# A change to a kernel

A Trainium2 kernel in raw Bass. Each change is traced through the code before it is run; then its result is given, and at the end why.

## The inputs

From the reference program:

~~~python
D_MODEL = 1024
BATCH = 1
SEQ = 1024
DEPTH = 2
DEC_BATCH = 8
DEC_SEQ = 1
PAST_LEN = 512
PAGE_SIZE = 128
N_A = DEPTH // 2
N_B = DEPTH - N_A
N_HEADS = 16
HEAD_DIM = D_MODEL // N_HEADS
CONV_W = 3
D_FF = -(-8 * D_MODEL // (3 * 256)) * 256
Q_BLOCK = 128
ALPHA = (2 * DEPTH) ** 0.25
BETA = (8 * DEPTH) ** -0.25
LN_EPS = 1e-5
ATTN_SCALE = HEAD_DIM ** -0.5
FORGET_BIAS = 3.0
kernel_name = "yoco_shortconv_fox_decoder_step"
_drawn_inputs = setup_inputs
def setup_inputs(seed: int = 0) -> dict:
    key = jax.random.key(seed)
    ks = jax.random.split(key, 20)
    n_pages = PAST_LEN // PAGE_SIZE
    n_used = DEC_BATCH * n_pages
    n_pool = (5 * n_used + 3) // 4
    def nrm(k, shape, s):
        return jax.random.normal(k, shape, jnp.float32) * s
    page_table = jax.random.permutation(ks[0], n_pool)[:n_used].reshape(DEC_BATCH, n_pages).astype(jnp.int32)
    d_inv = D_MODEL ** -0.5
    return {
        "x_prompt": nrm(ks[1], (BATCH, SEQ, D_MODEL), 1.0),
        "x_sample": nrm(ks[2], (DEC_BATCH, DEC_SEQ, D_MODEL), 1.0),
        "cache_k": nrm(ks[3], (n_pool, PAGE_SIZE, N_HEADS, HEAD_DIM), 1.0),
        "cache_v": nrm(ks[4], (n_pool, PAGE_SIZE, N_HEADS, HEAD_DIM), 1.0),
        "cache_logf": jax.nn.log_sigmoid(FORGET_BIAS + nrm(ks[5], (n_pool, PAGE_SIZE, N_HEADS), 1.0)),
        "state_conv": nrm(ks[6], (N_A, DEC_BATCH, CONV_W - 1, D_MODEL), 1.0),
        "page_table": page_table,
        "a_w_in": nrm(ks[7], (N_A, D_MODEL, 3 * D_MODEL), d_inv),
        "a_conv_w": nrm(ks[8], (N_A, CONV_W, D_MODEL), CONV_W ** -0.5),
        "a_w_out": nrm(ks[9], (N_A, D_MODEL, D_MODEL), BETA * d_inv),
        "b_w_q": nrm(ks[10], (N_B, D_MODEL, D_MODEL), d_inv),
        "b_w_o": nrm(ks[11], (N_B, D_MODEL, D_MODEL), BETA * d_inv),
        "kv_w": nrm(ks[12], (D_MODEL, 2 * D_MODEL), d_inv),
        "f_w": nrm(ks[13], (D_MODEL, N_HEADS), d_inv),
        "f_b": FORGET_BIAS + nrm(ks[14], (N_HEADS,), 0.1),
        "ffn_w_gu": nrm(ks[15], (DEPTH, D_MODEL, 2 * D_FF), d_inv),
        "ffn_w_down": nrm(ks[16], (DEPTH, D_FF, D_MODEL), BETA * D_FF ** -0.5),
        "ln_g": 1.0 + nrm(ks[17], (DEPTH, 2, D_MODEL), 0.02),
        "ln_b": nrm(ks[18], (DEPTH, 2, D_MODEL), 0.02),
    }
def setup_inputs(seed=0):
    import zlib
    import numpy as np
    out = dict(_drawn_inputs(seed))
    spreads = {}
    factors = {'cache_logf': 3.489}
    for name, (base, spread) in spreads.items():
        noise = np.random.default_rng([zlib.crc32(name.encode()), seed]).standard_normal(out[name].shape)
        drawn = base * np.exp(spread * noise) if base else spread * noise
        out[name] = __import__('jax').numpy.asarray(drawn.astype(out[name].dtype))
    for name, factor in factors.items():
        out[name] = (out[name] * factor).astype(out[name].dtype)
    return out
~~~

## The kernel

This version passes the check below. Parts that the changes do not touch are left out, as marked.

~~~python
from contextlib import ExitStack
import numpy as np
import concourse.bass as bass
from concourse import mybir
from concourse.alu_op_type import AluOpType as ALU
F32 = mybir.dt.float32
F32R = mybir.dt.float32r
BF16 = mybir.dt.bfloat16
I32 = mybir.dt.int32
ACT = mybir.ActivationFunctionType
AX = mybir.AxisListType.X
P = 128
D = 1024
KB = D // P
TP = 1024
# ... lines 16 to 19 left out
TB = TP // P
H = 16
DH = 64
# ... lines 23 to 31 left out
QSCALE = DH ** -0.5
# ... lines 33 to 45 left out
STEPS = TB // 2
PAIR = 2 * STEPS
# ... lines 48 to 61 left out
def f32(ap):
    return ap.bitcast(F32)
def build(nc, a):
    ctx = ExitStack()
    with ctx:
# ... lines 67 to 107 left out
        rs = ma.put("rs", [P, STEPS, 2], F32)
        ri = ma.put("ri", [P, STEPS, 2], F32)
        mx = ma.put("mx", [P, STEPS, 2], F32)
        nm = ma.put("nm", [P, STEPS, 2], F32)
# ... lines 112 to 120 left out
        one = ma.put("one", [P, P], F32)
# ... lines 122 to 171 left out
        qd = [aa.put(f"qd{e}", [P, TP], F32) for e in range(2)]
        kd = [aa.put(f"kd{e}", [P, TP], F32) for e in range(2)]
        vd = [aa.put(f"vd{e}", [P, TB, DH], F32) for e in range(2)]
        ncb = [aa.put(f"ncb{e}", [P, TP], F32) for e in range(2)]
        qa = [aa.put(f"qa{e}", [P, TP], F32R) for e in range(2)]
        kh = [aa.put(f"kh{e}", [P, TP], F32R) for e in range(2)]
        kl = [aa.put(f"kl{e}", [P, TP], F32R) for e in range(2)]
        vhl = [aa.put(f"vhl{e}", [P, TB, 2 * DH], F32R) for e in range(2)]
        ss = [aa.put(f"ss{j}", [P, 2, 2 * P * (j + 1)], F32) for j in range(STEPS)]
# ... lines 181 to 183 left out
        otmp = aa.put("otmp", [DH, 2, 2 * P], F32)
# ... lines 185 to 228 left out
        w_hi = sem("w_hi")
        w_lo = sem("w_lo")
# ... lines 231 to 238 left out
        bz_done = sem("bz_done")
        z_hi = sem("z_hi")
        crow_t = sem("crow_t")
        crow_done = sem("crow_done")
        stored = sem("stored")
        ln_sems = {k: sem(f"ln_{k}") for k in LN_COUNTS}
        ln = [Stage(ln_sems, {k: i * n for k, n in LN_COUNTS.items()}) for i in range(2 * DEPTH)]
        ffn_sems = {k: sem(f"ffn_{k}") for k in FFN_COUNTS}
        ffn = [Stage(ffn_sems, {k: l * n for k, n in FFN_COUNTS.items()}) for l in range(DEPTH)]
        orow_t = sem("orow_t")
        orow_a = sem("orow_a")
        orow_d = sem("orow_d")
        y_st = [sem(f"y_st{i}") for i in range(2)]
        kv = {k: sem(f"kv_{k}") for k in
              ("res", "v", "x", "vt", "kt", "vtok", "ktok", "st", "rowv", "rowk", "rowq", "f", "fa", "ft", "ftok",
# ... lines 254 to 260 stand in the diff
              ("lgd", "prod", "sc", "even", "qk", "qk2", "col", "tsc", "tlg", "sst", "slf", "soft", "exp", "pn",
               "pt", "pst", "pe", "o", "osum", "done")}
        kp_in = [sem(f"kp_in{g}") for g in range(PPB)]
        qb_in = [sem(f"qb_in{j}") for j in range(2)]
        vp_in = [sem(f"vp_in{j}") for j in range(2)]
        o_in = [sem(f"o_in{i}") for i in range(KB)]
        o_hi = sem("o_hi")
        o_lo = sem("o_lo")
        def apart(eng):
            eng.wait_ge(const_done, 1)
        def ffn_released(l, grp, r):
            st = f"ffn{l}"
            if r < 0:
                grp, r = grp - 1, r + 6
            if r in (2, 3):
# ... lines 276 to 280 left out
        def _(sp):
            def load(n, off, src, cols=None):
                s = off % WR
                if not (isinstance(n, int) and n < WR):
                    taken = n - WR + 1 if isinstance(n, int) else sp.to_reg(n - WR + 1)
                    apart(sp)
# ... lines 287 to 305 left out
            with sp.Fori(1, KB) as m:
# ... lines 307 to 313 left out
            def load_ffn(l):
# ... lines 315 to 325 left out
                with sp.Fori(1, FG) as grp:
# ... lines 327 to 334 left out
            def load_page(b, g, j):
                page = sp.value_load(pt[0:1, bass.ds(b * PPB + g, 1)], min_val=0, max_val=a["cache_k"].shape[0] - 1)
                used = sp.to_reg(PPB * b + g + 1) if not isinstance(b, int) else PPB * b + g + 1
                apart(sp)
# ... lines 339 to 353 left out
            with sp.Fori(0, KB // 2) as it:
# ... lines 355 to 361 left out
            with sp.Fori(KB // 2, KB - 1) as it:
# ... lines 363 to 367 left out
            def load_head(b, e):
                qsrc = q_t[bass.ds(b, 1), e * DH:(e + 1) * DH, 0:TP].rearrange("a p t -> (a p) t")
                ksrc = k_t[bass.ds(b, 1), e * DH:(e + 1) * DH, 0:TP].rearrange("a p t -> (a p) t")
                for half in range(2):
                    sp.dma_start(qd[e][half * DH:(half + 1) * DH, :], qsrc).then_inc(att_in[e], 16)
                    sp.dma_start(kd[e][half * DH:(half + 1) * DH, :], ksrc).then_inc(att_in[e], 16)
                sp.dma_start(vd[e][:, :, :], v_out[:, :, bass.ds(b * P + e * DH, DH)]).then_inc(att_in[e], 16)
# ... lines 375 to 381 left out
            def load_v_page(b, g):
                page = sp.value_load(pt[0:1, bass.ds(b * PPB + g, 1)], min_val=0, max_val=a["cache_v"].shape[0] - 1)
                used = sp.to_reg(PPB * b + g + 1)
                apart(sp)
                sp.wait_ge(sm["o"], used)
                sp.dma_start(vp[:, g % 2, :], v_page[bass.ds(page, 1), :, :].rearrange("a p d -> (a p) d")).then_inc(vp_in[g % 2], 16)
            sp.wait_ge(sm["pst"], 1)
            sp.wait_ge(sm["osum"], 1)
            for g in range(2):
                load_v_page(0, g)
            def store_head(b, e):
                apart(sp)
                sp.wait_ge(at["odone"], PAIR * b + STEPS * (e + 1) + 2)
                sp.dma_start(o_t[bass.ds(b, 1), e * DH:(e + 1) * DH, :].rearrange("a p t -> (a p) t"),
                             ost[e * DH:(e + 1) * DH, :]).then_inc(ost_st[e], 16)
# ... lines 397 to 407 stand in the diff
                        load_v_page(b, 2)
                        load_v_page(b, 3)
                store_head(b, 0)
                if not last:
                    load_v_page(b + 1, 0)
                    load_v_page(b + 1, 1)
                else:
                    sp.wait_ge(at["sdr"], 2 * PAIR * KB)
                    load_o(KB - 2)
                store_head(b, 1)
            def load_o(m):
# ... lines 419 to 425 stand in the diff
                sp.wait_ge(ost_st[e], 16 * KB)
            for m in range(KB - 2):
                load_o(m)
            heads(KB - 1, True)
            for e in range(2):
                sp.wait_ge(ost_st[e], 16 * KB + 16)
            load_o(KB - 1)
            for m in range(WR, KB):
                load(SLOTS["o"] + m, SLOTS["o"] + m, w_o[:, :, m * P:(m + 1) * P])
            load_ffn(1)
            for i in range(TB):
                sp.wait_ge(orow_a, i + 1)
                sp.wait_ge(orow_d, i + 1)
                sp.dma_start(y_out[:, i, :], yrow[:, i % 2, :]).then_inc(y_st[i % 2], 16)
            sp.wait_ge(orow_a, TB + 1)
# ... lines 441 to 446 left out
        def _(pool):
# ... lines 448 to 468 left out
            def low(n, off):
                s = off % WR
                pool.wait_ge(w_hi, n + 1)
                pool.tensor_tensor(wlo[:, s, :], wraw[:, s, :], f32(whi[:, s, :]), ALU.subtract).then_inc(w_lo, 1)
            for j in range(3):
                low(j, j)
            with pool.Fori(1, KB) as m:
# ... lines 476 to 500 left out
            def ln_low(i):
                s = ln[i]
                for c in range(NCH):
                    for m in range(KB):
                        j = c * KB + m
                        pool.wait_ge(*s.at("hi", j + 1))
                        pool.tensor_tensor(sl(xl[:, m, :], c), ln_y[:, j % 3, :], f32(sl(xh[:, m, :], c)),
                                           ALU.subtract).then_inc(s["lo"], 1)
            def ffn_low(l):
                n0 = SLOTS[f"ffn{l}"]
                low(n0 + 3, n0 + 3)
                with pool.Fori(1, FG) as grp:
# ... lines 513 to 527 left out
            def store_block(x_t, x, j, ready):
                apart(pool)
                pool.wait_ge(kv["x"], ready)
                pool.dma_start(x_t[bass.ds(x, 1), :, :].rearrange("a p t -> (a p) t"), stage[1 + j][:, :]).then_inc(kv[f"x{j}dma"], 16)
            def kvq_stores(it, keys, lows):
                x = 2 * it - (KB if keys else 0)
                blocks = [pool.to_reg(2 * it + j + 1) if not isinstance(it, int) else 2 * it + j + 1 for j in range(2)]
                v_ready = pool.to_reg(2 * it + 4) if not isinstance(it, int) else 2 * it + 4
                lows(0)
                lows(1)
                apart(pool)
# ... lines 539 to 543 left out
                for j in range(2):
                    if keys:
                        k_ready = pool.to_reg(2 * (x + j) + 4) if not isinstance(it, int) else 2 * (x + j) + 4
                        apart(pool)
                        pool.wait_ge(kv["ktok"], k_ready)
                        pool.dma_start(k_out[:, :, bass.ds((x + j) * P, P)], ktok[:, :, :]).then_inc(kv["kdma"], 16)
            with pool.Fori(0, KB // 2) as it:
                kvq_stores(it, False, lambda j: low(n0 + 3 * (it + 1) + j, n0 + j))
            pool.wait_ge(kv["rowq"], 1)
            pool.dma_start(q_new, stok[:, 2, :]).then_inc(kv["rowdma"], 16)
            pool.wait_ge(kv["f"], 9)
            pool.dma_start(negc, fr[:, 0:TP]).then_inc(kv["fdma"], 16)
            pool.wait_ge(kv["ftok"], 2)
            pool.dma_start(a["logf_prompt"].rearrange("b (i p) h -> p (b i) h", p=P), ftok[:, 0:TB, :]).then_inc(kv["fdma"], 16)
            pool.dma_start(a["logf_sample"].rearrange("b t h -> (b t) h"), ftok[0:NS, TB, :]).then_inc(kv["fdma"], 16)
            with pool.Fori(KB // 2, KB - 1) as it:
                kvq_stores(it, True, lambda j: low(n0 + 3 * (it + 1) + j, n0 + j))
            kvq_stores(KB - 1, True, lambda j: low(SLOTS["o"] + j, SLOTS["o"] + j))
            for k in ("rowv", "rowk"):
# ... lines 563 to 579 stand in the diff
        @block.scalar
        def _(act):
            def high(n, off, rel, r=None):
                s = off % WR
                use = (n - s) // WR + 1 if isinstance(n, int) else r
                act.wait_ge(w_loaded[s], 16 * use)
                if rel is not None:
                    act.wait_ge(*rel)
                act.activation(whi[:, s, :], wraw[:, s, :], ACT.Copy).then_inc(w_hi, 1)
            def use_of(n0, step, i, k):
                return (n0 + k - (n0 + k) % WR) // WR + (step // WR) * i + 1
            for m in range(KB):
                for j, (t0, t1) in enumerate(((0, 512), (512, TP), (TP, T))):
                    act.wait_ge(in_t, 3 * m + j + 1)
                    act.activation(xh[:, m, t0:t1], ps[:, 3 * (m % 2) + j, 0:t1 - t0], ACT.Copy).then_inc(in_hi, 1)
# ... lines 595 to 597 left out
            def conv_block(m):
                for c in range(NCH):
                    act.wait_ge(full[c], 3 * m + 1)
                    act.activation(sl(csb, c), ps[:, c, 0:CH], ACT.Copy).then_inc(free[c], 1)
                high(3 * m + 3, 0, (full[2], 3 * m + 1), r=m + 2)
                high(3 * m + 4, 1, (full[2], 3 * m + 2), r=m + 2)
                for c in range(NCH):
                    act.wait_ge(bz_done, 3 * m + c + 1)
                    act.activation(zh[:, bass.ds(m, 1), c * CH:(c + 1) * CH].rearrange("p a t -> p (a t)"),
                                   sl(bz, c), ACT.Copy).then_inc(z_hi, 1)
                high(3 * m + 5, 2, (full[2], 3 * m + 3), r=m + 2)
            with act.Fori(0, KB) as m:
# ... lines 610 to 618 left out
            def ln_finish(i, last=False):
# ... lines 620 to 623 left out
                for c in range(NCH):
                    act.wait_ge(*s.at("mean", c + 1))
                    act.activation(sl(ln_mu, c), ps[:, 3 + c, 0:CH], ACT.Copy).then_inc(s["mu"], 1)
# ... lines 627 to 634 left out
                for c in range(NCH):
                    for m in range(KB):
                        j = c * KB + m
                        act.wait_ge(*s.at("t", 2 * j + 2))
                        if last:
# ... lines 640 to 647 left out
                        act.activation(sl(xh[:, m, :], c), ln_y[:, j % 3, :], ACT.Copy).then_inc(s["hi"], 1)
# ... lines 649 to 659 left out
            def ffn_act(l):
# ... lines 661 to 667 left out
                def hidden(hc, slot):
                    for c in range(NCH):
                        act.wait_ge(*s.at("hid", hc + c + 1))
                        act.activation(sl(zh[:, slot, :], c), silu[:, c, :], ACT.Copy).then_inc(s["hi"], 1)
# ... lines 672 to 696 left out
                with act.Fori(0, (FG - 1) // 2) as i:
# ... lines 698 to 717 left out
            def take(g, dst, col, m, scale, done):
                for c in range(NCH):
                    act.wait_ge(full[c], g + 1)
                    act.activation(sl(dst, c), ps[:, c, 0:CH], ACT.Copy, scale=scale).then_inc(free[c], 1)
                act.wait_ge(free[NCH - 1], g + 1)
                act.activation(scol[:, col, bass.ds(m, 1), :].rearrange("p a t -> p (a t)"), dst[:, TP:T], ACT.Copy).then_inc(done, 1)
            def by_token(dst, bank, turned, copied, n):
                for half in range(2):
                    act.wait_ge(turned, n + half + 1)
                    act.activation(dst[:, 4 * half:4 * half + 4, :].rearrange("p a d -> p (a d)"),
                                   ps[:, bank + half, :], ACT.Copy).then_inc(copied, 1)
            def kvq(it, keys, nxt):
# ... lines 730 to 733 left out
                for j in range(2):
                    x = 2 * it + j - (KB if keys else 0)
                    if not (isinstance(it, int) and it == 0):
# ... lines 737 to 741 left out
                    if j == 0:
                        if not (isinstance(it, int) and it == 0):
                            act.wait_ge(kv["vdma"], 16 * it)
                        by_token(vtok, 3, kv["vt"], kv["vtok"], 2 * it + 2)
                for j in range(2):
                    if keys:
                        x = 2 * it + j - KB
                        if not (isinstance(x, int) and x == 0):
# ... lines 750 to 755 left out
            with act.Fori(1, KB // 2) as it:
                kvq(it, False, nxt_slots(it))
            act.wait_ge(kv["st"], 2)
            act.activation(stok[:, 2, :], ps[0:NS, 5:7, :].rearrange("p a d -> p (a d)"), ACT.Copy).then_inc(kv["rowq"], 1)
            kvq(KB // 2, True, nxt_slots(KB // 2))
            with act.Fori(KB // 2 + 1, KB - 1) as it:
                kvq(it, True, nxt_slots(it))
            kvq(KB - 1, True, nxt_slots(KB - 1))
            act.wait_ge(kv["st"], 4)
            act.activation(stok[:, 0, :], ps[0:NS, 3:5, :].rearrange("p a d -> p (a d)"), ACT.Copy).then_inc(kv["rowv"], 1)
            act.wait_ge(sm["tsc"], 1)
            act.activation(sst[:, 0:NPAST], ps[:, 4, :], ACT.Copy).then_inc(sm["sst"], 1)
            act.wait_ge(sm["soft"], 4)
            act.activation(sst[:, :], sst[:, :], ACT.Exp, bias=sml[:, 1:2], accum_out=sml[:, 2:3]).then_inc(sm["exp"], 1)
            act.wait_ge(sm["pt"], 1)
            act.activation(pst[:, :, :].rearrange("p a q -> p (a q)"), ps[:, 6, :], ACT.Copy).then_inc(sm["pst"], 1)
            def qk_high(b, e):
# ... lines 773 to 780 stand in the diff
                    act.wait_ge(at["ofull"], PAIR * (b - 1) + STEPS * (e + 1))
                act.activation(vhl[e][:, :, 0:DH], vd[e][:, :, :], ACT.Copy).then_inc(at["vhi"], 1)
            def exps(b, st, t):
                j = st % STEPS
                act.wait_ge(at["neg"], PAIR * b + st + 1)
                act.activation(ss[j][:, t, :], ss[j][:, t, :], ACT.Exp, bias=nm[:, j, t:t + 1],
                               accum_out=rs[:, j, t:t + 1]).then_inc(at["exp"], 1)
            def pt_high(b, st, g):
                tg = groups(st) + g
                act.wait_ge(at["tfull"], groups(PAIR) * b + tg + 1)
                act.activation(pth[:, st % 2, 2 * g:2 * g + 2, :].rearrange("p a q -> p (a q)"),
                               ps[:, 4 + tg % 2, :], ACT.Copy).then_inc(at["pthi"], 1)
            def o_half(b, st):
                act.wait_ge(at["ofull"], PAIR * b + st + 1)
                act.activation(otmp[:, st % 2, :], ps[DH:P, 6 + st % 2, 0:2 * P], ACT.Copy).then_inc(at["ohalf"], 1)
            def step(b, st, last=False):
                if st % PAIR == 0:
                    qk_high(b + st // PAIR, 1)
                if st == STEPS and not last:
                    qk_high(b + 1, 0)
                for g in range(STEPS):
                    if g < width(st):
                        pt_high(b, st, g)
                    if g < 2 and not (last and st + 2 >= PAIR):
# ... lines 805 to 807 left out
                if st == STEPS + 1 and not last:
# ... lines 809 to 819 left out
            with act.Fori(0, KB - 1) as b:
# ... lines 821 to 827 left out
            act.wait_ge(sm["done"], 1)
            for m in range(KB):
                act.wait_ge(o_in[m], 16)
                act.activation(zh[:, m, 0:TP], oraw[:, OSLOT[m], :], ACT.Copy).then_inc(o_hi, 1)
                act.activation(zh[:, m, TP:T], osm[:, m, :], ACT.Copy).then_inc(o_hi, 1)
# ... lines 833 to 837 left out
            ln_finish(3, last=True)
            for i in range(TB + 1):
# ... lines 840 to 843 left out
                act.activation(yrow[0:rows, i % 2, 512:D], ps[0:rows, 2 * (i % 2) + 1, :], ACT.Copy).then_inc(orow_a, 1)
        @block.vector
        def _(dve):
            for n, (s, credit) in enumerate(((ffn[0]["sum"], DBANKS), (at["ptlo"], 2), (at["odone"], 2),
# ... lines 848 to 854 left out
            for m in range(KB):
                for j, (t0, t1) in enumerate(((0, 512), (512, TP), (TP, T))):
                    dve.wait_ge(in_hi, 3 * m + j + 1)
                    dve.tensor_tensor(xl[:, m, t0:t1], ps[:, 3 * (m % 2) + j, 0:t1 - t0], f32(xh[:, m, t0:t1]),
                                      ALU.subtract).then_inc(in_lo, 1)
            dve.memset(ubuf[:, 0:HIST], 0.0).then_inc(conv, 1)
            dve.wait_ge(vec_done, 2)
            def conv_block(m):
                n = CONV_STEPS * m + 1
                dve.tensor_copy(cw[:, :], vec[:, bass.ds(m, 1), :].rearrange("p a r -> p (a r)")).then_inc(conv, 1)
                for c in range(NCH):
                    dve.wait_ge(full[c], 3 * m + 2)
                    dve.wait_ge(free[c], 3 * m + 1)
                    dve.tensor_tensor(ubuf[:, HIST + c * CH:HIST + (c + 1) * CH], sl(csb, c), ps[:, c, 0:CH],
                                      ALU.mult).then_inc(free[c], 1)
# ... lines 870 to 873 left out
                dve.tensor_scalar(zbuf[:, :], ubuf[:, HIST:HIST + T], w[2], None, ALU.mult).then_inc(conv, 1)
                dve.wait_ge(conv, n + 2)
                hist = cw[:, R_STATE:R_CONV].rearrange("p (b j) -> p j b", j=HIST)
                for j in (0, 1):
                    dve.scalar_tensor_tensor(zbuf[:, 0:TP], ubuf[:, j:j + TP], w[j], zbuf[:, 0:TP],
                                             ALU.mult, ALU.add).then_inc(conv, 1)
                    dve.scalar_tensor_tensor(zbuf[:, TP:T], hist[:, j, :], w[j], zbuf[:, TP:T],
                                             ALU.mult, ALU.add).then_inc(conv, 1)
# ... lines 882 to 886 left out
                for c in range(NCH + 1):
                    if c < NCH:
                        dve.wait_ge(full[c], 3 * m + 3)
                        dve.tensor_tensor(sl(bz, c), sl(zbuf, c), ps[:, c, 0:CH], ALU.mult).then_inc(bz_done, 1)
                    if c > 0:
                        conv_low(m, c - 1)
            def conv_low(m, c):
                dve.wait_ge(z_hi, 3 * m + c + 1)
                dve.tensor_tensor(zl[:, bass.ds(m, 1), c * CH:(c + 1) * CH].rearrange("p a t -> p (a t)"),
                                  sl(bz, c), f32(zh[:, bass.ds(m, 1), c * CH:(c + 1) * CH]).rearrange("p a t -> p (a t)"),
                                  ALU.subtract).then_inc(free[c], 1)
            with dve.Fori(0, KB) as m:
# ... lines 899 to 902 left out
            def ln_diff(i, m, final):
# ... lines 904 to 907 left out
                dve.tensor_tensor(ln_d[:, m % 2, :], x32[:, m, :], x32[:, 0, :], ALU.subtract).then_inc(s["d"], 1)
# ... lines 909 to 914 left out
            def ln_finish(i, last=False):
# ... lines 916 to 918 left out
                for c in range(NCH):
                    dve.scalar_tensor_tensor(sl(ln_mp, c), sl(ln_s1, c), 1.0 / KB, sl(x32[:, 0, :], c),
                                             ALU.mult, ALU.add).then_inc(w, 1)
                for c in range(NCH):
                    dve.wait_ge(*s.at("mu", c + 1))
                    dve.tensor_tensor(sl(ln_v, c), sl(ln_mp, c), sl(ln_mu, c), ALU.subtract).then_inc(s["dev"], 1)
                dve.wait_ge(*s.at("s2", KB - 1))
                dve.wait_ge(*s.at("m2", NCH))
                dve.scalar_tensor_tensor(ln_m2[:, :], ln_m2[:, :], -1.0 / KB, ln_s2[:, :], ALU.mult, ALU.add).then_inc(s["dsum0"], 1)
# ... lines 928 to 934 left out
                dve.reciprocal(crs[:, :], crs[:, :]).then_inc(s["rstd"], 1)
                dve.wait_ge(*s.at("rstd", 2))
                dve.tensor_tensor(ctmp[:, :], crs[:, :], crs[:, :], ALU.mult).then_inc(s["rstd"], 1)
                dve.wait_ge(*s.at("rstd", 3))
                dve.tensor_tensor(ctmp[:, :], ctmp[:, :], cvar[:, :], ALU.mult).then_inc(s["rstd"], 1)
                dve.wait_ge(*s.at("rstd", 4))
                dve.tensor_scalar(ctmp[:, :], ctmp[:, :], -0.5, 1.5, ALU.mult, ALU.add).then_inc(s["rstd"], 1)
                dve.wait_ge(*s.at("rstd", 5))
                dve.tensor_tensor(crs[:, :], crs[:, :], ctmp[:, :], ALU.mult).then_inc(s["rstd"], 1)
                dve.wait_ge(*s.at("rstd", 6))
                for c in range(NCH):
                    dve.tensor_tensor(ln_g[:, c * BPC:(c + 1) * BPC, :],
                                      ident[0:TC, 0:TC].unsqueeze(1).to_broadcast([TC, BPC, TC]),
                                      crs[:, c * BPC:(c + 1) * BPC].unsqueeze(2).to_broadcast([TC, BPC, TC]),
                                      ALU.mult).then_inc(s["diag"], 1)
                for j in range(NCH * KB):
# ... lines 951 to 953 left out
                    dve.tensor_tensor(ln_t[:, j % 3, :], sl(x32[:, m, :], c), sl(ln_mu, c), ALU.subtract).then_inc(s["t"], 1)
# ... lines 955 to 957 left out
                    dve.tensor_tensor(ln_t[:, j % 3, :], ln_t[:, j % 3, :], ps[:, 3 + c, 0:CH], ALU.mult).then_inc(s["t"], 1)
            def proj(stage, i, first):
                g0 = UNITS[stage]
                s = ln[i]
                for m in range(KB):
                    if first and m == KB - 1:
                        dve.wait_ge(stored, 16 * 3)
                    for c in range(NCH):
                        dve.wait_ge(full[c], g0 + m + 1)
                        xm = sl(x32[:, m, :], c)
                        if first:
                            dve.scalar_tensor_tensor(xm, f32(sl(xh[:, m, :], c)), ALPHA, ps[:, c, 0:CH],
                                                     ALU.mult, ALU.add).then_inc(free[c], 1)
                        else:
                            dve.tensor_tensor(xm, xm, ps[:, c, 0:CH], ALU.add).then_inc(free[c], 1)
                    for c in range(NCH):
                        xm = sl(x32[:, m, :], c)
                        dve.wait_ge(free[c], g0 + m + 1)
                        if first:
                            dve.scalar_tensor_tensor(xm, f32(sl(xl[:, m, :], c)), ALPHA, xm,
                                                     ALU.mult, ALU.add).then_inc(s["r"], 1)
# ... lines 979 to 986 left out
            def ffn_dve(l, i):
                g0 = UNITS[f"ffn{l}"]
                s = ffn[l]
                def hidden(g, hc, slot):
                    for c in range(NCH + 1):
                        if c < NCH:
                            dve.wait_ge(full[c], g + 2)
                            dve.wait_ge(free[c], g + 1)
                            dve.tensor_tensor(silu[:, c, :], silu[:, c, :], ps[:, c, 0:CH], ALU.mult).then_inc(s["hid"], 1)
                        if c > 0:
                            d = c - 1
                            dve.wait_ge(*s.at("hi", hc + d + 1))
                            dve.tensor_tensor(sl(zl[:, slot, :], d), silu[:, d, :], f32(sl(zh[:, slot, :], d)),
                                              ALU.subtract).then_inc(free[d], 1)
                def down(grp, last=False):
                    first = isinstance(grp, int) and grp == 0
                    for m in range(KB):
                        for c in range(NCH):
# ... lines 1005 to 1009 left out
                            if first:
                                dve.scalar_tensor_tensor(xm, f32(sl(xh[:, m, :], c)), ALPHA, part,
                                                         ALU.mult, ALU.add).then_inc(s["sum"], 1)
                            else:
                                dve.tensor_tensor(xm, xm, part, ALU.add).then_inc(s["sum"], 1)
                        if first:
                            for c in range(NCH):
                                xm = sl(x32[:, m, :], c)
                                dve.wait_ge(*s.at("sum", DBANKS + m * NCH + c + 1))
                                dve.scalar_tensor_tensor(xm, f32(sl(xl[:, m, :], c)), ALPHA, xm,
                                                         ALU.mult, ALU.add).then_inc(s["res"], 1)
                        if last and m >= 1:
# ... lines 1022 to 1031 left out
                with dve.Fori(1, (FG - 1) // 2) as it:
# ... lines 1033 to 1044 left out
            dve.scalar_tensor_tensor(fe[:, :], fw1[:, :], -1.0, fe[:, :], ALU.add, ALU.subtract).then_inc(kv["f"], 1)
            dve.reciprocal(fr[:, :], fw1[:, :]).then_inc(kv["f"], 1)
            dve.wait_ge(kv["f"], 3)
            dve.tensor_tensor(fe[:, :], fe[:, :], fr[:, :], ALU.mult).then_inc(kv["f"], 1)
# ... lines 1049 to 1052 left out
            dve.tensor_tensor(fz[:, :], fz[:, :], fl[:, :], ALU.subtract).then_inc(kv["f"], 1)
# ... lines 1054 to 1058 left out
            dve.tensor_scalar(fr[:, 0:TP], fr[:, 0:TP], -1.0, None, ALU.mult).then_inc(kv["f"], 1)
            dve.tensor_tensor(flast[:, :, :], ident[0:H, 0:H].unsqueeze(1).to_broadcast([H, NS, H]),
                              fz[:, TP:T].unsqueeze(2).to_broadcast([H, NS, H]), ALU.mult).then_inc(sm["qk2"], 1)
            for m in range(KB):
                dve.tensor_scalar(x32[:, m, :], f32(xh[:, m, :]), ALPHA, None, ALU.mult).then_inc(kv["res"], 1)
                dve.wait_ge(kv["res"], 2 * m + 1)
                dve.scalar_tensor_tensor(x32[:, m, :], f32(xl[:, m, :]), ALPHA, x32[:, m, :], ALU.mult, ALU.add).then_inc(kv["res"], 1)
# ... lines 1066 to 1069 left out
            def score(b, g):
                made = dve.to_reg(PPB * b + g + 1)
                apart(dve)
                dve.wait_ge(sm["prod"], made)
                dve.tensor_reduce(sc[:, g, bass.ds(b * H, H)], kp[:, g, :].rearrange("p (h d) -> p h d", d=DH),
                                  AX, ALU.add).then_inc(sm["sc"], 1)
            with dve.Fori(0, NS // 2) as it:
                for j in range(2):
                    b = 2 * it + j
                    dve.wait_ge(qb_in[j], 16 * it + 16)
                    for g in range(PPB):
                        dve.wait_ge(kp_in[g], 16 * b + 16)
                        dve.tensor_tensor(kp[:, g, :], kp[:, g, :], qb[:, j, :], ALU.mult).then_inc(sm["prod"], 1)
# ... lines 1083 to 1089 left out
            dve.tensor_copy(side[:, :].rearrange("p (t d) -> p t d", t=2), even[:, :].unsqueeze(2).to_broadcast([P, 2, DH])).then_inc(sm["even"], 1)
            dve.wait_ge(sm["qk"], 1)
            dve.wait_ge(kv["x"], 2 * KB)
            for t in range(2):
                rows = slice(t * DH, (t + 1) * DH)
                dve.tensor_tensor(qk[rows, :, :, t].rearrange("p b k -> p k b"), scol[rows, 1, :, :], scol[rows, 2, :, :],
                                  ALU.mult).then_inc(sm["qk2"], 1)
# ... lines 1097 to 1103 left out
            dve.wait_ge(sm["slf"], 3)
            dve.tensor_tensor_scan(scm[:, :], slf[:, :], slf[:, :], 0.0, ALU.add, ALU.bypass).then_inc(sm["soft"], 1)
            dve.wait_ge(sm["soft"], 1)
            dve.wait_ge(sm["sst"], 1)
            dve.tensor_tensor(sst[:, :], sst[:, :], scm[:, :], ALU.subtract).then_inc(sm["soft"], 1)
            dve.wait_ge(sm["soft"], 2)
            dve.tensor_reduce(sml[:, 0:1], sst[:, :], AX, ALU.max).then_inc(sm["soft"], 1)
            dve.wait_ge(sm["soft"], 3)
            dve.tensor_scalar(sml[:, 1:2], sml[:, 0:1], -1.0, None, ALU.mult).then_inc(sm["soft"], 1)
            dve.wait_ge(sm["exp"], 1)
            dve.reciprocal(sml[:, 3:4], sml[:, 2:3]).then_inc(sm["soft"], 1)
            dve.wait_ge(sm["soft"], 5)
            dve.tensor_scalar(sst[:, :], sst[:, :], sml[:, 3:4], None, ALU.mult).then_inc(sm["pn"], 1)
            dve.wait_ge(sm["pn"], 1)
            dve.tensor_scalar(pnew[:, :, :], own[:, :, :], sst[:, NPAST:NPAST + 1], None, ALU.mult).then_inc(sm["pn"], 1)
# ... lines 1119 to 1131 stand in the diff
                scored = 2 * s + t + 1 if isinstance(s, int) else dve.to_reg(2 * s + t + 1)
                apart(dve)
                dve.wait_ge(at["sfull"], scored)
                dve.tensor_tensor_reduce(ss[j][:, t, :],
                                         ps[:, 2 * t:2 * t + 2, :].rearrange("p a k -> p (a k)")[:, 0:2 * P * width(st)],
                                         ncb[st // STEPS % 2][:, 0:2 * P * width(st)], 1.0, -3e38, ALU.add, ALU.max,
                                         mx[:, j, t:t + 1]).then_inc(at["sdr"], 1)
# ... lines 1139 to 1147 stand in the diff
                dve.tensor_tensor(ptl[:, st % 2, 2 * g:2 * g + 2, :].rearrange("p a q -> p (a q)"),
                                  ps[:, 4 + tg % 2, :],
                                  f32(pth[:, st % 2, 2 * g:2 * g + 2, :]).rearrange("p a q -> p (a q)"),
                                  ALU.subtract).then_inc(at["ptlo"], 1)
            def o_sum(b, st):
                e, j = st // STEPS % 2, st % STEPS
                dve.wait_ge(at["ohalf"], PAIR * b + st + 1)
                dve.wait_ge(ost_st[e], 16 * (b + st // PAIR + 1))
                dve.tensor_tensor(ost[e * DH:(e + 1) * DH, j * 2 * P:(j + 1) * 2 * P], ps[0:DH, 6 + st % 2, 0:2 * P],
# ... lines 1157 to 1180 stand in the diff
                paged = dve.to_reg(PPB * b + PPB + 2) if not isinstance(b, int) else PPB * b + PPB + 2
                apart(dve)
                dve.wait_ge(sm["o"], paged)
                for t in range(2):
                    rows = slice(t * DH, (t + 1) * DH)
                    last = dve.tensor_reduce(opast[rows, bass.ds(b, 1), :].rearrange("p a k -> p (a k)"),
# ... lines 1187 to 1200 stand in the diff
                for st in range(2, PAIR + 2):
                    step(b, st)
                sample_sum(b)
            for st in range(2, PAIR):
                step(KB - 1, st, True)
            for st in range(PAIR - 2, PAIR):
                o_sum(KB - 1, st)
            sample_sum(KB - 1)
            dve.wait_ge(sm["osum"], NS + 1)
            dve.tensor_tensor(osm[:, :, :], opast[:, :, :].rearrange("p b k -> p k b"), onew[:, :, :], ALU.add).then_inc(sm["done"], 1)
            for m in range(KB):
                if m == STEPS - 1:
                    for e in range(2):
                        dve.wait_ge(ost_st[e], 16 * KB + 16)
                dve.wait_ge(o_hi, 2 * m + 2)
                dve.tensor_tensor(zl[:, m, TP:T], osm[:, m, :], f32(zh[:, m, TP:T]), ALU.subtract)
                dve.tensor_tensor(zl[:, m, 0:TP], oraw[:, OSLOT[m], :], f32(zh[:, m, 0:TP]), ALU.subtract).then_inc(o_lo, 1)
# ... lines 1218 to 1220 left out
            ln_finish(3, last=True)
# ... lines 1222 to 1228 left out
        def _(pe):
# ... lines 1230 to 1233 left out
            def unit(n, off, g, mh, ml, ready=None):
# ... lines 1235 to 1237 left out
                for c in range(NCH):
                    if not (isinstance(g, int) and g == 0):
# ... lines 1240 to 1269 left out
            with pe.Fori(1, KB) as m:
# ... lines 1271 to 1294 left out
            def ffn_pe(l):
# ... lines 1296 to 1326 left out
                with pe.Fori(0, (FG - 1) // 2) as i:
# ... lines 1328 to 1337 left out
            def transposes(src, bank, done):
                for half in range(2):
# ... lines 1340 to 1342 left out
                    mm.then_inc(done, 1)
# ... lines 1344 to 1356 left out
            with pe.Fori(0, KB // 2) as it:
# ... lines 1358 to 1368 left out
            with pe.Fori(KB // 2, KB) as it:
# ... lines 1370 to 1389 left out
                mm = pe.transpose(ps[:, 5, g * P:(g + 1) * P], lg[:, g, :], ident[:, :])
            mm.then_inc(sm["tlg"], 1)
            pe.wait_ge(sm["qk2"], 3)
            pe.matmul(ps[:, 7, SCOL:SCOL + 1], qk[:, :, :, :].rearrange("p b k t -> p (b k t)"), one[:, 0:1],
                      start=True, stop=True).then_inc(sm["col"], 1)
            pe.matmul(ps[:, 7, SCOL + 1:SCOL + 2], flast[:, :, :].rearrange("p b h -> p (b h)"), one[0:H, 0:1],
                      start=True, stop=True).then_inc(sm["col"], 1)
            pe.wait_ge(sm["pn"], 1)
            for g in range(PPB):
                mm = pe.transpose(ps[:, 6, g * P:(g + 1) * P], sst[:, g * P:(g + 1) * P], ident[:, :])
            mm.then_inc(sm["pt"], 1)
            pe.wait_ge(sm["pn"], 2)
            pe.matmul(ps[:, 7, SCOL:SCOL + KB * NS], side[:, :], pnew[:, :, :].rearrange("p k b -> p (k b)"),
                      start=True, stop=True).then_inc(sm["pe"], 1)
            def scores(b, st, t):
# ... lines 1405 to 1411 stand in the diff
                for k0 in range(0, 2 * P * (j + 1), 512):
                    k1 = min(k0 + 512, 2 * P * (j + 1))
                    out = ps[:, 2 * t + k0 // 512, 0:k1 - k0]
                    pe.matmul(out, q, kh[e][:, k0:k1], start=True, stop=False)
                    if k1 == 2 * P * (j + 1):
                        w = out[:, k1 - k0 - (2 - t) * P:k1 - k0]
                        pe.matmul(w, identb[:, :], mask[:, 0:(2 - t) * P], start=False, stop=False)
                    mm = pe.matmul(out, q, kl[e][:, k0:k1], start=False, stop=True)
                mm.then_inc(at["sfull"], 1)
            def turn(b, st, g):
                s = PAIR * b + st
# ... lines 1423 to 1433 stand in the diff
                        mm = pe.transpose(ps[:, 4 + tg % 2, (2 * i + t) * P:(2 * i + t + 1) * P],
                                          ss[j][:, t, (2 * g + i) * P:(2 * g + i + 1) * P], ident[:, :])
                mm.then_inc(at["tfull"], 1)
            def values(b, st, g):
                e, n = st // STEPS % 2, width(st)
                if g == 0:
                    pe.wait_ge(at["odone"], PAIR * b + st + 1)
                    if st % STEPS == 0:
                        pe.wait_ge(at["vlo"], 2 * b + st // STEPS + 1)
                pe.wait_ge(at["ptlo"], groups(PAIR) * b + groups(st) + g + 1 + 2)
                out = ps[:, 6 + st % 2, 0:2 * P]
                for k in (2 * g, 2 * g + 1):
                    pe.matmul(out, vhl[e][:, k, :], pth[:, st % 2, k, :], start=k == 0, stop=False)
                    mm = pe.matmul(out, vhl[e][:, k, :], ptl[:, st % 2, k, :], start=False, stop=k == 2 * n - 1)
                if g == n - 1:
# ... lines 1449 to 1458 left out
            def step(b, st, last=False):
                n = width(st - 1)
                for g in range(STEPS):
                    if g < width(st):
                        turn(b, st, g)
                    if g < 2:
                        if not (last and st + 3 >= PAIR):
# ... lines 1466 to 1481 left out
            with pe.Fori(0, KB - 1) as b:
# ... lines 1483 to 1486 left out
            for g in range(STEPS):
# ... lines 1488 to 1509 left out
def width(st):
    return st % STEPS + 1
def groups(st):
    return sum(width(i) for i in range(st))
_INS = ["x_prompt", "x_sample", "cache_k", "cache_v", "cache_logf", "state_conv", "page_table", "a_w_in", "a_conv_w",
        "a_w_out", "b_w_q", "b_w_o", "kv_w", "f_w", "f_b", "ffn_w_gu", "ffn_w_down", "ln_g", "ln_b"]
_OUTS = [("y_prompt", (1, TP, D)), ("y_sample", (NS, 1, D)), ("k_prompt", (1, TP, H, DH)), ("v_prompt", (1, TP, H, DH)),
         ("logf_prompt", (1, TP, H)), ("conv_prompt", (1, 1, HIST, D)), ("k_sample", (NS, 1, H, DH)),
         ("v_sample", (NS, 1, H, DH)), ("logf_sample", (NS, 1, H)), ("conv_sample", (1, NS, HIST, D))]
# ... lines 1519 to 1534 left out
~~~

## The check

Each version is built for the chip and then run in the instruction-level simulator with its race detector on. The run must end, and the outputs must be finite and agree with the reference within bounds. A version can fail by a data race, a semaphore race, a deadlock, NaN or inf, wrong values, a read of memory that it has not written, or a refusal by the build. The simulator fills memory that was never written with NaN and refuses most reads of bytes that still belong to an earlier tile.

## Change 1, to the kernel above

~~~diff
--- before.py
+++ after.py
@@ -254,7 +254,7 @@
                "vdma", "kdma", "x0dma", "x1dma", "rowdma", "s3dma", "fdma")}
         att_in = [sem(f"att_in{e}") for e in range(2)]
         at = {k: sem(f"at_{k}") for k in
-              ("qkhi", "vhi", "qklo", "vlo", "normd", "sfull", "sdr", "neg", "exp", "rinv", "norm", "tfull", "pthi", "ptlo",
+              ("qhi", "khi", "vhi", "qlo", "klo", "vlo", "sfull", "sdr", "neg", "exp", "rinv", "norm", "tfull", "pthi", "ptlo",
                "ofull", "ohalf", "odone")}
         ost_st = [sem(f"ost_st{e}") for e in range(2)]
         sm = {k: sem(f"sm_{k}") for k in
@@ -397,11 +397,11 @@
             def heads(b, last):
                 for e in range(2):
                     if not last:
-                        qk_done, v_done, c_done = (sp.to_reg(n) for n in (4 * b + 2 * e + 2, 2 * b + e + 1,
-                                                                          2 * (PAIR * b + STEPS * (e + 1))))
+                        split, c_done = (sp.to_reg(n) for n in (2 * b + e + 1, 2 * (PAIR * b + STEPS * (e + 1))))
                         apart(sp)
-                        sp.wait_ge(at["qklo"], qk_done)
-                        sp.wait_ge(at["vlo"], v_done)
+                        sp.wait_ge(at["qlo"], split)
+                        sp.wait_ge(at["klo"], split)
+                        sp.wait_ge(at["vlo"], split)
                         sp.wait_ge(at["sdr"], c_done)
                         load_head(b + 1, e)
                     if e == 0:
@@ -419,7 +419,8 @@
                 sp.dma_start(oraw[:, OSLOT[m], :], o_t[m]).then_inc(o_in[m], 16)
             with sp.Fori(0, KB - 1) as b:
                 heads(b, False)
-            sp.wait_ge(at["qklo"], 4 * KB)
+            sp.wait_ge(at["qlo"], 2 * KB)
+            sp.wait_ge(at["klo"], 2 * KB)
             sp.wait_ge(at["vlo"], 2 * KB)
             sp.wait_ge(at["sdr"], 2 * (PAIR * KB - STEPS))
             for e in range(2):
@@ -563,17 +564,19 @@
                 pool.wait_ge(kv[k], 1)
             pool.dma_start(a["v_sample"].rearrange("b t h d -> b (t h d)"), stok[:, 0, :]).then_inc(kv["s3dma"], 16)
             pool.dma_start(a["k_sample"].rearrange("b t h d -> b (t h d)"), stok[:, 1, :]).then_inc(kv["s3dma"], 16)
-            def norm(b, st):
-                s = PAIR * b + st
-                for t in range(1 if width(st) == STEPS else 2):
-                    inverted = 2 * s + t + 1 if isinstance(s, int) else pool.to_reg(2 * s + t + 1)
-                    apart(pool)
-                    pool.wait_ge(at["rinv"], inverted)
-                    j = st % STEPS
-                    pool.tensor_scalar(ss[j][:, t, :], ss[j][:, t, :], ri[:, j, t:t + 1], None, ALU.mult).then_inc(at["norm"], 1)
-            with pool.Fori(0, KB) as b:
-                for st in range(PAIR):
-                    norm(b, st)
+            def k_low(b, e):
+                pool.wait_ge(at["khi"], 2 * b + e + 1)
+                pool.tensor_tensor(kl[e][:, :], kd[e][:, :], f32(kh[e][:, :]), ALU.subtract).then_inc(at["klo"], 1)
+            def v_low(b, e):
+                pool.wait_ge(at["vhi"], 2 * b + e + 1)
+                pool.tensor_tensor(vhl[e][:, :, DH:P], vd[e][:, :, :], f32(vhl[e][:, :, 0:DH]), ALU.subtract).then_inc(at["vlo"], 1)
+            for e in range(2):
+                k_low(0, e)
+                v_low(0, e)
+            with pool.Fori(1, KB) as b:
+                for e in range(2):
+                    k_low(b, e)
+                    v_low(b, e)
             proj_low("o", 2)
             ffn_low(1)
             ln_sums(3)
@@ -773,8 +776,8 @@
                 act.wait_ge(att_in[e], 16 * 6 * (b + 1))
                 if not (isinstance(b, int) and b == 0):
                     act.wait_ge(at["sfull"], 2 * (PAIR * (b - 1) + STEPS * (e + 1)))
-                act.activation(qa[e][:, :], qd[e][:, :], ACT.Copy).then_inc(at["qkhi"], 1)
-                act.activation(kh[e][:, :], kd[e][:, :], ACT.Copy).then_inc(at["qkhi"], 1)
+                act.activation(qa[e][:, :], qd[e][:, :], ACT.Copy).then_inc(at["qhi"], 1)
+                act.activation(kh[e][:, :], kd[e][:, :], ACT.Copy).then_inc(at["khi"], 1)
             def v_high(b, e):
                 act.wait_ge(att_in[e], 16 * 6 * (b + 1))
                 if not (isinstance(b, int) and b == 0):
@@ -1119,13 +1122,9 @@
             dve.wait_ge(sm["pe"], 1)
             dve.tensor_tensor(onew[:, :, :].rearrange("p k b -> p (k b)"), ps[:, 7, SCOL:SCOL + KB * NS],
                               scol[:, 0, :, :].rearrange("p k b -> p (k b)"), ALU.mult).then_inc(sm["osum"], 1)
-            def qk_low(b, e):
-                dve.wait_ge(at["qkhi"], 4 * b + 2 * e + 2)
-                dve.tensor_tensor(qa[e][DH:P, :], qd[e][DH:P, :], f32(qa[e][DH:P, :]), ALU.subtract).then_inc(at["qklo"], 1)
-                dve.tensor_tensor(kl[e][:, :], kd[e][:, :], f32(kh[e][:, :]), ALU.subtract).then_inc(at["qklo"], 1)
-            def v_low(b, e):
-                dve.wait_ge(at["vhi"], 2 * b + e + 1)
-                dve.tensor_tensor(vhl[e][:, :, DH:P], vd[e][:, :, :], f32(vhl[e][:, :, 0:DH]), ALU.subtract).then_inc(at["vlo"], 1)
+            def q_low(b, e):
+                dve.wait_ge(at["qhi"], 2 * b + e + 1)
+                dve.tensor_tensor(qa[e][DH:P, :], qd[e][DH:P, :], f32(qa[e][DH:P, :]), ALU.subtract).then_inc(at["qlo"], 1)
             def maxima(b, st, t):
                 s = PAIR * b + st
                 j = st % STEPS
@@ -1139,9 +1138,15 @@
                 if t == 1:
                     dve.wait_ge(at["sdr"], 2 * s + 2)
                     dve.tensor_scalar(nm[:, j, :], mx[:, j, :], -1.0, None, ALU.mult).then_inc(at["neg"], 1)
-            def inverse(b, st, t):
-                dve.wait_ge(at["exp"], 2 * (PAIR * b + st) + t + 1)
-                dve.reciprocal(ri[:, st % STEPS, t:t + 1], rs[:, st % STEPS, t:t + 1]).then_inc(at["rinv"], 1)
+            def inverse(b, st):
+                j = st % STEPS
+                dve.wait_ge(at["exp"], 2 * (PAIR * b + st) + 2)
+                dve.reciprocal(ri[:, j, :], rs[:, j, :]).then_inc(at["rinv"], 1)
+            def norm(b, st):
+                j = st % STEPS
+                dve.wait_ge(at["rinv"], PAIR * b + st + 1)
+                for t in range(2):
+                    dve.tensor_scalar(ss[j][:, t, :], ss[j][:, t, :], ri[:, j, t:t + 1], None, ALU.mult).then_inc(at["norm"], 1)
             def pt_low(b, st, g):
                 tg = groups(st) + g
                 dve.wait_ge(at["pthi"], groups(PAIR) * b + tg + 1)
@@ -1157,24 +1162,16 @@
                                   otmp[:, st % 2, :], ALU.add).then_inc(at["odone"], 1)
             def step(b, st, last=False):
                 if st % PAIR == 0:
-                    qk_low(b + st // PAIR, 1)
+                    q_low(b + st // PAIR, 1)
                 if st == STEPS and not last:
-                    qk_low(b + 1, 0)
-                if width(st + 1) == STEPS and not (last and st + 1 >= PAIR):
-                    j = STEPS - 1
-                    dve.wait_ge(at["rinv"], 2 * (PAIR * b + st + 1) + 2)
-                    dve.tensor_scalar(ss[j][:, 1, :], ss[j][:, 1, :], ri[:, j, 1:2], None, ALU.mult).then_inc(at["normd"], 1)
+                    q_low(b + 1, 0)
                 for g in range(STEPS):
                     if g < width(st):
                         pt_low(b, st, g)
                     if g < 2 and not (last and st + 3 >= PAIR):
                         maxima(b, st + 3, g)
                     if g >= 2 and not (last and st + 2 >= PAIR):
-                        inverse(b, st + 2, g - 2)
-                if st % PAIR == 1:
-                    v_low(b + st // PAIR, 1)
-                if st == STEPS + 1 and not last:
-                    v_low(b + 1, 0)
+                        (inverse, norm)[g - 2](b, st + 2)
                 if st >= 2:
                     o_sum(b, st - 2)
             def sample_sum(b):
@@ -1187,14 +1184,13 @@
                                              ps[rows, 7, SCOL:SCOL + PPB * H].rearrange("p (g k t) -> p t k g", g=PPB, t=2)[:, t],
                                              AX, ALU.add)
                 last.then_inc(sm["osum"], 1)
-            qk_low(0, 0)
-            v_low(0, 0)
+            q_low(0, 0)
             for st in range(3):
                 for t in range(2):
                     maxima(0, st, t)
             for st in range(2):
-                for t in range(2):
-                    inverse(0, st, t)
+                inverse(0, st)
+                norm(0, st)
             for st in range(2):
                 step(0, st)
             with dve.Fori(0, KB - 1) as b:
@@ -1405,7 +1401,8 @@
                 s = PAIR * b + st
                 e, j = st // STEPS % 2, st % STEPS
                 if j == 0 and t == 0:
-                    pe.wait_ge(at["qklo"], 4 * (b + st // PAIR) + 2 * e + 2)
+                    pe.wait_ge(at["qlo"], 2 * (b + st // PAIR) + e + 1)
+                    pe.wait_ge(at["klo"], 2 * (b + st // PAIR) + e + 1)
                 if not (isinstance(b, int) and b == 0 and st == 0):
                     pe.wait_ge(at["sdr"], 2 * s - 2 + t + 1)
                 q = qa[e][:, (2 * j + t) * P:(2 * j + t + 1) * P]
@@ -1423,11 +1420,7 @@
                 j = st % STEPS
                 tg = groups(st) + g
                 if g == 0:
-                    pool_tiles = 4 * STEPS - 2
-                    done = (st // PAIR) * pool_tiles + 2 * (st % PAIR) - st % PAIR // STEPS + (1 if j == STEPS - 1 else 2)
-                    pe.wait_ge(at["norm"], pool_tiles * b + done)
-                    if j == STEPS - 1:
-                        pe.wait_ge(at["normd"], 2 * b + st // STEPS + 1)
+                    pe.wait_ge(at["norm"], 2 * s + 2)
                 pe.wait_ge(at["ptlo"], groups(PAIR) * b + tg + 1)
                 for i in range(2):
                     for t in range(2):
~~~

### Trace

1. Hunks in order.
 - Semaphores: `qkhi`, `qklo` and `normd` go; `qhi`, `khi`, `qlo` and `klo` come (net one more).
 - SP `heads`: waits `qlo`, `klo` and `vlo` at `split = 2b+e+1` before reloading `qd`, `kd`, `vd`. The tail waits 2*KB on each.
 - Pool: `norm` goes; `k_low` writes `kl`, `v_low` writes the low half of `vhl`.
 - Scalar `qk_high`: increments `qhi` after `qa`, `khi` after `kh`.
 - Vector: `qk_low` becomes `q_low`, `v_low` leaves, `inverse` takes both columns, `norm` scales `ss` on the Vector engine, and `step` and the prologue follow.
 - PE: `scores` waits `qlo` and `klo`; `turn` waits `norm >= 2*s + 2`.

2. Counts of the high copies. `qk_high` adds one to `qhi` and one to `khi`. Its printed order is (b,1) at `st % PAIR == 0`, then (b+1,0) at `st == STEPS`. With (0,0) first, pair (b,e) is copy number 2b+e+1: (0,0) is 1, (0,1) is 2, (4,1) is 10, (7,1) is 16. `q_low` runs (0,0) in the prologue, (0,1) in step 0, (1,0) in step 4, so `qlo` uses the same numbers. Pool runs k(0,0), v(0,0), k(0,1), v(0,1), then b = 1..7, giving `klo` and `vlo` 2b+e+1 and 16 in total. The SP tail value 2*KB = 16 is met.

3. Does `k_low` overwrite `kl[e]` while PE reads the previous head? `qk_high` waits `sfull >= 2*(PAIR*(b-1) + STEPS*(e+1))` before its copies. For b=1, e=0 that is 8: two tiles for each of steps 0..3, the last users of `kl[0]`. `khi` fires after that wait, and Pool waits on `khi`. Ordered. `v_low` is covered likewise by `ofull >= PAIR*(b-1) + STEPS*(e+1)` in `v_high`, then `vhi`.

4. Does PE see complete operands? `scores` at j=0, t=0 waits both counts. For b=0, st=8 it asks 2*1+0+1 = 3, head (1,0). `klo` 3 implies `khi` 3, so `kh` is ready; `qlo` 3 implies `qhi` 3, so the top and corrected bottom of `qa` are ready. `values` keeps `vlo >= 2b + st//STEPS + 1`: 1, 2, then 3 for st=8. Matches.

5. May SP refill `qd`, `kd`, `vd` too early? Readers of `kd` are the `kh` copy and `k_low`; `klo` covers both. Readers of `qd` are the `qa` copy and `q_low`; `qlo` covers both. `vd` is covered by `vlo`. The `sdr` wait for `ncb` stays.

6. `inverse` and `norm`. `inverse(b,st)` waits `exp >= 2s+2`, both columns: 2 at s=0, 16 at s=7, 128 at s=63. It adds one to `rinv`. `norm` waits `rinv >= s+1`, then issues two multiplies, each adding one to `norm`. The Trainium skill's Vector page warns that a just-written [P,1] scalar is read stale by the next op on the same engine with no semaphore between them; the `rinv` wait supplies one. `ss` itself was written by the exponentials, covered by the `exp` wait in `inverse` ahead on the same queue.

7. Is every step normalised once? The prologue does 0 and 1; step st does st+2: `(inverse, norm)[g - 2]` gives `inverse` at g=2 and `norm` at g=3, one call each. The loop handles st 2..9, thus 4..11; the last block's steps 2..5 do 4..7 and then `last and st + 2 >= PAIR` stops. The total is 128 increments, and `turn` asks 2s+2, at most 128. No credit enters: the old value at st=0 was 2 without one.

8. Reuse of `ss[j]`: `maxima(st+3)` writes `ss[(st-1)%4]`, last read by transposes of step st-1. In step st it follows `pt_low(st,0)`, whose `pthi` wait implies `tfull` for a group of step st, later on PE than all of st-1. The `norm` multiplies precede those transposes through PE's `norm` wait. `ri[:, j]` is rewritten four steps later, after the same chain. `rs[:, j]` is rewritten by Scalar only after a `neg` issued past the completed `rinv` wait. `nm` keeps its cover, since `exp` at 2s+2 is waited long before.

9. Can the engines block one another? In DVE step st, `inverse(st+2)` at g=2 needs exponentials of st+2, which Scalar issues at g=0 and 1 after `pt_high(st,0)` and `(st,1)`. Those need `neg` of st+2, made in DVE step st-1. PE's `turn(st+2)` needs `norm` from DVE step st, whose `pt_low` waits need only PE's `turn(st)`. In DVE step 0, `q_low(0,1)` needs the Scalar copy at the head of its step 0. Nothing points back.

10. Pool's in-order queue: `v_low(b,e)` stands ahead of `k_low(b,e+1)`. The old DVE order put each v split (st%PAIR==1, st==STEPS+1) before the next head's q/k split, and printed Scalar branches place work at STEPS+1 similarly. `vhi` thus does not wait on a later `khi`. Pool first passes `rowv` and `rowk`. `rowv` is printed before Scalar's attention part. `rowk`'s producer is in left-out lines, yet the printed streams from the softmax to the first `maxima` on DVE hold none, so it lies earlier.

11. First write of `kl` by a new engine in a reused arena. The overlay layout is left out. Scalar reaches `qk_high` after `sm["pt"] >= 1`, PE raises that after `pn >= 1`, and DVE raises `pn` after its page scores and softmax. Pool inherits this through `khi`. Of the DVE work after it, only `pnew` and `onew`, which are distinct names, remain before attention. No conflict is visible.

12. Pool now finishes early and enters `proj_low("o", 2)`. `low` waits `w_hi >= n+1`, produced by Scalar's `high`; the placement of those highs is left out. Later Pool stages wait on their own stage semaphores in the printed parts.

13. Legality: Pool subtracts SBUF operands only, F32 minus bitcast F32 into F32R, the same form as `low`. `q_low` starts all operands at partition 64. `norm` uses an F32 [P,1] scalar from SBUF. The reciprocal covers [P,2], both columns written. The arithmetic is unchanged.

14. Weighing: counts, reuse and order close. The riskiest new access is Pool's write of `kl[e]`, closed by `pool.wait_ge(at["khi"], 2 * b + e + 1)` behind Scalar's `sfull` wait. The remaining doubt is the unseen arena overlay and Pool's earlier start on the output weights. The forecast is a pass.

Verdict before the run: it passes the check (chance of passing: 85 in 100).

### Result

The version passed the check.

## Why change 1 passed

A near version failed with a data race:

~~~text
RaceCondition: Serialization hazard (Pool instruction with Q7 core 4 reading SBUF partitions 64-79 then Pool instruction with Q7 core 0 reading SBUF partitions 64-79): the earlier instruction is Pool instruction #238 and engine Pool is only synchronized with Pool instructions through #230 when the current instruction issues; two Q7 cores both reading, or both writing, the same 16 SBUF partitions at the same time can corrupt data and hang the Pool engine (seen on trn2 hardware). Make the Pool engine wait for the earlier instruction's completion before it issues the current one.
Earlier instruction:
[cut]
~~~

From that version to this one (the hunks that bear on the fault; 5 others are left out):

~~~diff
--- before.py
+++ after.py
@@ -564,17 +565,16 @@
             pool.dma_start(a["v_sample"].rearrange("b t h d -> b (t h d)"), stok[:, 0, :]).then_inc(kv["s3dma"], 16)
             pool.dma_start(a["k_sample"].rearrange("b t h d -> b (t h d)"), stok[:, 1, :]).then_inc(kv["s3dma"], 16)
-            def qk_low(b, e):
-                pool.wait_ge(at["qkhi"], 4 * b + 2 * e + 2)
-                pool.tensor_tensor(qa[e][DH:P, :], qd[e][DH:P, :], f32(qa[e][DH:P, :]), ALU.subtract).then_inc(at["qklo"], 1)
-                pool.tensor_tensor(kl[e][:, :], kd[e][:, :], f32(kh[e][:, :]), ALU.subtract).then_inc(at["qklo"], 1)
+            def k_low(b, e):
+                pool.wait_ge(at["khi"], 2 * b + e + 1)
+                pool.tensor_tensor(kl[e][:, :], kd[e][:, :], f32(kh[e][:, :]), ALU.subtract).then_inc(at["klo"], 1)
             def v_low(b, e):
                 pool.wait_ge(at["vhi"], 2 * b + e + 1)
                 pool.tensor_tensor(vhl[e][:, :, DH:P], vd[e][:, :, :], f32(vhl[e][:, :, 0:DH]), ALU.subtract).then_inc(at["vlo"], 1)
             for e in range(2):
-                qk_low(0, e)
+                k_low(0, e)
                 v_low(0, e)
             with pool.Fori(1, KB) as b:
                 for e in range(2):
-                    qk_low(b, e)
+                    k_low(b, e)
                     v_low(b, e)
             proj_low("o", 2)
@@ -1123,4 +1123,7 @@
             dve.tensor_tensor(onew[:, :, :].rearrange("p k b -> p (k b)"), ps[:, 7, SCOL:SCOL + KB * NS],
                               scol[:, 0, :, :].rearrange("p k b -> p (k b)"), ALU.mult).then_inc(sm["osum"], 1)
+            def q_low(b, e):
+                dve.wait_ge(at["qhi"], 2 * b + e + 1)
+                dve.tensor_tensor(qa[e][DH:P, :], qd[e][DH:P, :], f32(qa[e][DH:P, :]), ALU.subtract).then_inc(at["qlo"], 1)
             def maxima(b, st, t):
                 s = PAIR * b + st
@@ -1159,4 +1162,8 @@
                                   otmp[:, st % 2, :], ALU.add).then_inc(at["odone"], 1)
             def step(b, st, last=False):
+                if st % PAIR == 0:
+                    q_low(b + st // PAIR, 1)
+                if st == STEPS and not last:
+                    q_low(b + 1, 0)
                 for g in range(STEPS):
                     if g < width(st):
@@ -1178,4 +1185,5 @@
                                              AX, ALU.add)
                 last.then_inc(sm["osum"], 1)
+            q_low(0, 0)
             for st in range(3):
                 for t in range(2):
~~~

The easiest place to break was the split work moved onto Pool. `k_low` and `v_low` access every partition from 0, for example `kl[e][:, :]`, `kd[e][:, :]` and `f32(kh[e][:, :])`, so each Q7 core meets the same partitions in every one of these back-to-back instructions. The lower-half correction `qa[e][DH:P, :]`, which starts at partition 64, stays on the Vector engine in `q_low`.

The near version issued that correction from Pool's `qk_low`. Cores are counted from the operand's start partition, so core 0 then reads partitions 64-79, which core 4 reads in a full-height instruction. The message reports this order: core 4, then core 0. The earlier instruction is #238, while Pool is synchronized only through #230. It is likely a full-height subtraction followed by the `qa` one; the message names no buffer. `pool.wait_ge(at["qkhi"], 4 * b + 2 * e + 2)` waits on Scalar copies, not on Pool's own completion. The `qa` and `kl` subtractions had no wait between them at all.

The deciding rule, two cores reading the same 16 partitions at once, comes from the message. The Trainium skill's GPSIMD page supplies the background that consecutive Pool instructions are no barrier between cores.

On a chip. No chip run of this version is shown, and a pass in the simulator leaves that open.

The trace in hindsight. The forecast was right. Steps 2 to 9 close the counts, buffer reuse and engine cycle, and their recounted values hold: 2b+e+1 per head, 16 in total, `sfull` 8 for head (1,0), `norm` 128 at the end. The omission is in step 13: it notes that `q_low` starts at partition 64 and that Pool's operands are in SBUF, but never asks which Q7 core meets which partitions across neighbouring Pool instructions. Step 14 therefore names a different riskiest access. Steps 9, 10, 11 and 12 rested partly on left-out lines: the placement of exponentials and v copies, the producer of `rowk`, the arena overlay, and the placement of `high`. The pass settles those doubts for the simulator only.

To carry over. When elementwise work moves to Pool, compare the start partitions of neighbouring Pool instructions: a read (or write) starting at 64 beside a full-height read (or write) starting at 0 puts two Q7 cores on the same partitions unless Pool waits for its own earlier completion.
